# A change to a kernel

A Trainium2 kernel in raw Bass. Each change is traced through the code before it is run; then its result is given, and at the end why.

## The inputs

From the reference program:

~~~python
D_MODEL = 2048
BATCH = 1
SEQ = 256
DEPTH = 2
D_MIX = D_MODEL
EPS = 1e-6
SWA_HEAD_DIM = 64
SWA_HEADS = D_MIX // 2 // SWA_HEAD_DIM
SWA_KV_HEADS = 4
SWA_GROUP = SWA_HEADS // SWA_KV_HEADS
SWA_WIDTH = SWA_HEADS * SWA_HEAD_DIM
SWA_KV_WIDTH = SWA_KV_HEADS * SWA_HEAD_DIM
WINDOW = 128
ROT_DIM = SWA_HEAD_DIM // 4
ROPE_THETA = 500000.0
SG_WIDTH = D_MIX // 4
SG_GROUPS = 8
SG_GROUP_DIM = SG_WIDTH // SG_GROUPS
SG_CHUNK = 128
GLA_HEADS = 4
GLA_WIDTH = D_MIX // 4
GLA_DV = GLA_WIDTH // GLA_HEADS
GLA_DK = GLA_DV // 2
GLA_KEY_WIDTH = GLA_HEADS * GLA_DK
GLA_GATE_RANK = 16
GLA_GATE_TAU = 16.0
GLA_CHUNK = 64
IN_SIZES = (SWA_WIDTH, SWA_KV_WIDTH, SWA_KV_WIDTH,
            SG_WIDTH, SG_WIDTH,
            GLA_KEY_WIDTH, GLA_KEY_WIDTH, GLA_WIDTH,
            GLA_GATE_RANK,
            D_MIX)
IN_PROJ_WIDTH = SWA_WIDTH + 2 * SWA_KV_WIDTH + 2 * SG_WIDTH + 2 * GLA_KEY_WIDTH + GLA_WIDTH + GLA_GATE_RANK + D_MIX
CHUNK = 64
Q_BLOCK = 128
HA = 8
HB = 4
def setup_inputs(seed=0):
    out = dict(first_inputs(seed))
    for name, value in second_inputs(seed + 1).items():
        if name != "x":
            out[name + "_2"] = value
    return out
def setup_inputs(seed=0):
    import zlib
    import numpy as np
    out = dict(_drawn_inputs(seed))
    spreads = {}
    factors = {'swa_sinks': 7.861,
     'sg_ln_g': 6.328,
     'sg_ln_b': 8.0,
     'gla_b_gate': 3.141,
     'gla_norm_g': 2.973,
     'attn_norm_2': 3.655,
     'q_a_norm_2': 8.0,
     'kv_a_norm_2': 8.0,
     'lambda_q1_2': 7.929,
     'lambda_q2_2': 3.064,
     'lambda_k2_2': 3.648,
     'diff_subln_2': 5.616,
     'rel_bias_2': 7.268,
     'final_norm_2': 2.797}
    for name, (base, spread) in spreads.items():
        noise = np.random.default_rng([zlib.crc32(name.encode()), seed]).standard_normal(out[name].shape)
        drawn = base * np.exp(spread * noise) if base else spread * noise
        out[name] = __import__('jax').numpy.asarray(drawn.astype(out[name].dtype))
    for name, factor in factors.items():
        out[name] = (out[name] * factor).astype(out[name].dtype)
    return out
~~~

## The kernel

This version passes the check below. Parts that the changes do not touch are left out, as marked.

~~~python
from contextlib import ExitStack
import math
import numpy as np
import concourse.bass as bass
from concourse import mybir
F32 = mybir.dt.float32
F32R = mybir.dt.float32r
I32 = mybir.dt.int32
ACT = mybir.ActivationFunctionType
ALU = mybir.AluOpType
AX = mybir.AxisListType
P = 128
TOK = 2
D = 2048
KC = D // P
DEPTH = 2
# ... lines 17 to 21 left out
COLS = 512
HD = 64
QH, KVH = 16, 4
C_Q, C_K, C_V, C_SU, C_SV, C_CQ, C_CK, C_CV, C_CG, C_Z = 0, 1024, 1280, 1536, 2048, 2560, 2816, 3072, 3584, 3600
W1 = 5648
SGG, SGD = 8, 64
GH, GDK, GDV, RANK = 4, 64, 128, 16
LEVELS = 7
HALF = 8
C_CQ2, C_CKV, C_KR, C_QB, C_KB, C_VB, C_QC, C_KC, C_VC = 0, 384, 512, 576, 1088, 1600, 2112, 2624, 3136
W2 = 3648
HA, NOPE, ROPE, VA = 8, 128, 64, 128
# ... lines 34 to 85 left out
        return self.n[sem.name]
    def so_far(self, sem):
        return self.n.get(sem.name, 0)
class Job:
# ... lines 90 to 95 stand in the diff
        self.groups = [(k, min(per, chunks - k)) for k in range(0, chunks, per)]
def build(nc, io):
    ctx = ExitStack()
    with ctx:
# ... lines 100 to 119 left out
        hT_hi = sb("hT_hi", [P, KC, 2 * P], F32R)
        hT_lo = sb("hT_lo", [P, KC, 2 * P], F32R)
# ... lines 122 to 129 left out
        cols1 = sb("cols1", [P, DEPTH, 90])
        mod = sb("mod", [P, DEPTH, 3 * KC])
        cols2 = sb("cols2", [P, DEPTH, 36])
        c_col = sb("c_col", [P, KC])
        minus_half = sb("minus_half", [P, 8])
        stat = sb("stat", [P, 64])
# ... lines 136 to 145 left out
        proj = A1("proj", [P, TOK, W1])
# ... lines 147 to 150 left out
        hcol = A1("hcol", [P, KC])
        gcol = A1("gcol", [P, KC])
# ... lines 153 to 170 left out
        sgw = A1("sgw", [P, SGG, P])
        sgln = A1("sgln", [P, 2, COLS])
        gq = A1k("gq", [P, 2, 2, 2 * P])
        qlev = A1k("qlev", [P, 2, 2, 2 * P])
# ... lines 175 to 180 stand in the diff
        A2 = Area(work_at)
        proj2 = A2("proj2", [P, TOK, W2])
        qm = A2("qm", [P, TOK, HA * (NOPE + ROPE)])
# ... lines 184 to 186 left out
        probs2 = A2("probs2", [P, 2, COLS])
# ... lines 188 to 208 left out
        junk_m = A2m("junk_m", [P, COLS])
# ... lines 210 to 215 left out
        ps = ctx.enter_context(nc.psum_tensor("ps", [P, 8, COLS], F32))
        def sem(name):
            return ctx.enter_context(nc.semaphore(name))
        raw_landed = [sem(f"raw_landed{i}") for i in range(RAW_SLOTS)]
        class S:
# ... lines 221 to 228 left out
            act_evacuated = sem("act_evacuated")
            dve_evacuated = sem("dve_evacuated")
# ... lines 231 to 242 left out
            rstd_ready = sem("rstd_ready")
# ... lines 244 to 253 left out
            xn_ready = sem("xn_ready")
            y_ready = sem("y_ready")
            x_ready = sem("x_ready")
# ... lines 257 to 267 left out
        jobs = {}
# ... lines 269 to 273 left out
        mod_sums = {}
        mod_end = {}
# ... lines 276 to 279 left out
        def plan(job, mods=(), num=0, den=1):
            job.L, job.T = state["L"], state["T"]
            job.E = state[job.evac]
            n = job.tiles * len(job.groups)
            for q in range(n):
                i, (k0, cnt) = q // len(job.groups), job.groups[q % len(job.groups)]
                c0 = job.col0 + i * job.width
                loads.append((job.w[k0 * P:(k0 + cnt) * P, c0:c0 + job.width], cnt, job.width))
                group_at.append(len(loads) - 1)
                L = state["L"]
                for _ in range((q + 1) * num // den - q * num // den):
                    if mods:
                        l, t, g = mods.pop(0)
                        mods_after.setdefault(L, []).append(mod_group(l, t, g))
                        if g == MOD_GROUPS - 1:
                            mod_sums[L + 1] = (l, t)
                state["L"] += 1
            state["T"] += job.tiles
            state[job.evac] += job.tiles
            jobs[job.name] = job
            order.append(job)
        MOD_TILES = 3 * D // COLS
        MOD_GROUPS = KC // 2
        hT = (hT_hi, hT_lo)
        mods_first = [mod_group(0, t, g) for t in range(8) for g in range(MOD_GROUPS)]
        mods = [(0, t, g) for t in range(8, MOD_TILES) for g in range(MOD_GROUPS)]
        for l in range(DEPTH):
            w = io["w_in"][l]
            if l + 1 < DEPTH:
                mods += [(l + 1, t, g) for t in range(MOD_TILES) for g in range(MOD_GROUPS)][:8 * MOD_GROUPS]
# ... lines 310 to 328 stand in the diff
                plan(Job(f"up{l}{h}", io["w_up_2"][l], KC, UPC, COLS, hT, col0=h * UPC))
                plan(Job(f"down{l}{h}", io["w_down_2"][l, h * UPC:(h + 1) * UPC], UPC // P, D, COLS,
                         (uT_hi, uT_lo), evac="dve"))
        def each_group(jobs_):
            for job in jobs_:
                for i in range(job.tiles):
                    for j in range(len(job.groups)):
                        yield job, i, j, job.L + i * len(job.groups) + j
        def count(jobs_):
            return sum(job.tiles * len(job.groups) for job in jobs_) + 1
        def take(steps, k):
            for _ in range(k):
                next(steps)
        def finish(steps):
            for _ in steps:
                pass
        def share(total, slots):
            return [(s + 1) * total // slots - s * total // slots for s in range(slots)]
        def interleave(wide, total, mixer, slots):
            for k in share(total, slots):
                take(wide, k)
                next(mixer)
            finish(mixer)
        def bank(job, i, t):
            return 2 * ((job.T + i) % 2) + t
# ... lines 354 to 366 left out
        def repeat(ap, times):
            return ap.unsqueeze(1).broadcast_to([ap.shape[0], times, ap.shape[-1]])
# ... lines 369 to 403 left out
        GLA_SLOTS = 3 + LEVELS + 1 + 3
        MIX1_SLOTS = 1 + swa.slots() + 3 + GLA_SLOTS
# ... lines 406 to 411 left out
        def rstd_value(l, k):
            return 4 * DEPTH + 4 * l + k + 1
        def x_complete(eng, l, half):
            if half == 1:
                eng.wait_ge(S.dve_evacuated, jobs[f"oc{l}"].E + 4)
            elif l:
                eng.wait_ge(S.dve_evacuated, jobs[f"down{l - 1}1"].E + 4)
            else:
                eng.wait_ge(S.x_ready, 4 * DEPTH)
        @block.sync
        def _(sp):
            sp.dma_start(c_col[:], io["c"]).then_inc(S.const_landed, 16)
            sp.dma_start(cst[:], io["const"]).then_inc(S.const_landed, 16)
            sp.dma_start(cols1[:], io["cols1"]).then_inc(S.const_landed, 16)
            sp.dma_start(x[:], io["x"][0].rearrange("(t p) n -> p t n", p=P)).then_inc(S.x_landed, 16)
            for G, (src, cnt, width) in enumerate(loads):
# ... lines 428 to 430 left out
                dst = raw[:, slot, 0:cnt * width].rearrange("p (c n) -> p c n", c=cnt)
                sp.dma_start(dst, src.rearrange("(c p) n -> p c n", p=P)).then_inc(raw_landed[slot], 16)
# ... lines 433 to 437 left out
        def _(pool):
            n = Tally()
            def rsqrt(cnt, at=0):
                pool.wait_ge(S.var_ready, n(S.var_ready))
                pool.tensor_tensor(stat[:, 8 + at:8 + at + cnt], stat[:, at:at + cnt], minus_half[:, 0:cnt], ALU.pow
                                   ).then_inc(S.rstd_ready, 1)
            pool.memset(minus_half[:], -0.5).then_inc(S.pool_step, 1)
            pool.wait_ge(S.pool_step, 1)
            for dst, src in ((cols2[:], io["cols2"]), (stat[:, 32:34].bitcast(I32), io["positions"]),
# ... lines 447 to 450 left out
                pool.dma_start(dst, src).then_inc(S.small_landed, 16)
            for l in range(DEPTH):
                if l:
                    pool.wait_ge(S.x_ready, 4 * l)
# ... lines 455 to 459 left out
                for lev in range(1, LEVELS + 2):
                    pool.wait_ge(S.gla_q, n(S.gla_q))
                    pool.tensor_tensor(klev[:, lev % 2], glf[:, lev % 2], gq[:, 1], ALU.mult).then_inc(S.gla_k, 1)
# ... lines 463 to 477 left out
            pool.wait_ge(S.dve_evacuated, jobs["down11"].E + 4)
# ... lines 479 to 481 left out
        def _(act):
            n = Tally()
            def link(ins):
                ins.then_inc(S.act_step, 1)
                act.wait_ge(S.act_step, n(S.act_step))
            def hi(job, j, L):
                G = group_at[L]
                act.wait_ge(raw_landed[G % RAW_SLOTS], 16 * (G // RAW_SLOTS + 1))
                if L >= SPLIT_SLOTS:
                    act.wait_ge(S.group_multiplied, L - SPLIT_SLOTS + 1)
                w = job.groups[j][1] * job.width
                act.activation(w_hi[:, L % SPLIT_SLOTS, 0:w], raw[:, G % RAW_SLOTS, 0:w], ACT.Copy
# ... lines 494 to 502 stand in the diff
                    for t in range(TOK):
                        a = act.activation(u_nat[:, i % 2, t], ps[:, bank(job, i, t)], ACT.Relu, scale=stat[:, 8 + t:9 + t])
                        a.then_inc(S.act_evacuated if t else S.act_step, 1)
                    act.wait_ge(S.act_step, n(S.act_step))
                    act.wait_ge(S.act_evacuated, job.E + i + 1)
# ... lines 508 to 521 stand in the diff
                        link(act.activation(probs[:, t], src, ACT.Square, accum_out=stat[:, 16 + 4 * t + i:17 + 4 * t + i]))
                    elif kind == "uq":
                        dst, scale = qm[:, t, c:c + job.width], stat[:, 12 + t:13 + t]
# ... lines 525 to 530 stand in the diff
                n(S.act_step)
            def split_bank(dst, b, scale=None, bias=None):
                act.wait_ge(S.act_bank_filled, n(S.act_bank_filled))
                u = n(S.lhs_hi) - 1
                if u >= 2:
                    act.wait_ge(S.lhs_ready, u - 1)
                src = ps[:, 6 + (n.so_far(S.act_bank_filled) - 1) % 2]
                if scale is None:
                    act.activation(hf[:, u % 2].rearrange("p c n -> p (c n)"), src, ACT.Copy).then_inc(S.act_bank_drained, 1)
                    act.wait_ge(S.act_bank_drained, n.so_far(S.act_bank_filled))
                else:
                    for c in range(2):
                        k = 2 * b + c
                        kw = {"bias": bias[:, k:k + 1]} if bias is not None else {}
                        a = act.activation(hf[:, u % 2, c], src[:, c * 2 * P:(c + 1) * 2 * P],
                                           ACT.Identity if kw else ACT.Copy, scale=scale[:, k:k + 1], **kw)
# ... lines 547 to 549 left out
                act.activation(dst[:, 2 * b:2 * b + 2].rearrange("p c n -> p (c n)"),
                               hf[:, u % 2].rearrange("p c n -> p (c n)"), ACT.Copy).then_inc(S.lhs_hi, 1)
            def square_sums(i, src, junk):
                for t in range(TOK):
# ... lines 554 to 564 stand in the diff
                        if j == 0:
                            split_bank(lead[0], at, *lead[1:])
                    hi(job, j, L)
                    if lead and job is first and i == 0 and j + 1 < len(job.groups):
                        split_bank(lead[0], at + j + 1, *lead[1:])
                    last = len(job.groups) - 1
# ... lines 571 to 584 stand in the diff
                b = 6 + (n.so_far(S.act_bank_filled) - 1) % 2
                act.activation(dst, ps[0:dst.shape[0], b, 0:width], ACT.Copy, scale=scale).then_inc(S.act_bank_drained, 1)
            def attention(m):
                for i, (dst, sources, rows) in enumerate(m.prep):
                    bank_copy(dst, len(sources) * P)
# ... lines 590 to 627 left out
            def mixers1(l):
                yield
                yield from attention(swa)
                for _ in range(3):
                    yield
                yield from gla(l)
            def mla_steps(l):
                act.wait_ge(S.lam_in, l + 1)
                act.activation(stat[:, 48:50], stat[:, 48:50], ACT.Exp).then_inc(S.lam_exp, 1)
# ... lines 637 to 650 left out
            act.wait_ge(S.x_landed, 16)
            for l in range(DEPTH):
                for i in range(D // COLS):
                    if l:
# ... lines 655 to 678 stand in the diff
                    act.wait_ge(S.squares_ready, n(S.squares_ready))
                finish(steps)
                act.wait_ge(S.rstd_ready, rstd_value(l, 1))
                finish(wide([q, k], (cT_hi, cols2[:, l, 32:36])))
                steps = wide([r])
                interleave(steps, count([r]), mla_steps(l), 1 + mla.slots())
                finish(steps)
                oa, ob, oc_ = (jobs[f"{name}{l}"] for name in ("oa", "ob", "oc"))
# ... lines 687 to 695 stand in the diff
            def link(ins):
                ins.then_inc(S.dve_step, 1)
                dve.wait_ge(S.dve_step, n(S.dve_step))
            def lo(job, j, L):
                dve.wait_ge(S.hi_ready, L + 1)
                w, s = job.groups[j][1] * job.width, L % SPLIT_SLOTS
                dve.tensor_tensor(w_lo[:, s, 0:w], raw[:, group_at[L] % RAW_SLOTS, 0:w], w_hi[:, s, 0:w].bitcast(F32),
                                  ALU.subtract).then_inc(S.group_read, 1)
            def evacuate(job, i):
                dve.wait_ge(S.group_multiplied, tile_multiplied(job, i))
                if job.E + i:
                    dve.wait_ge(S.dve_evacuated, job.E + i)
# ... lines 708 to 712 left out
                a.then_inc(S.dve_evacuated, 1)
            def dve_bank():
                u = n(S.dve_bank_filled)
                dve.wait_ge(S.dve_bank_filled, u)
                return 4 + (u - 1) % 2
            def drained(ins):
                ins.then_inc(S.dve_bank_drained, 1)
                dve.wait_ge(S.dve_bank_drained, n(S.dve_bank_drained))
# ... lines 721 to 733 left out
            def mod_out(l, t):
                b = dve_bank()
                drained(dve.tensor_tensor(mod[:, l, 4 * t:4 * t + 4], ps[:, b, 0:4],
                                          cols1[:, l, 16 + 4 * t:20 + 4 * t], ALU.add))
            def wide(jobs_, lead=None):
                first, prev = jobs_[0], None
                for job, i, j, L in each_group(jobs_):
                    if lead and job is first and i == 0:
                        at = job.lhs0 // 2
                        if j == 0:
                            split_bank(*lead, at)
                    lo(job, j, L)
                    if lead and job is first and i == 0 and j + 1 < len(job.groups):
                        split_bank(*lead, at + j + 1)
                    if L in mod_sums:
                        mod_out(*mod_sums[L])
                    for m in mods_after.get(L, ()):
                        mod_product(*m)
                    last = len(job.groups) - 1
                    if j == min(1, last) and prev:
                        evacuate(*prev)
                    if job.kind == "up" and i and j == 7:
                        turned(i - 1)
                    if job.kind == "down" and i == 0 and j == 7:
                        turned(UPC // COLS - 1)
                    if j == last:
                        prev = (job, i) if job.evac == "dve" else None
                    yield
                if prev:
                    evacuate(*prev)
                yield
# ... lines 765 to 770 left out
            def turned(i):
                for half in range(2):
# ... lines 773 to 775 left out
                    dve.tensor_scalar(h_, ps[:, b], 1.0, None, ALU.mult).then_inc(S.uT_ready, 1)
                    dve.wait_ge(S.uT_ready, n(S.uT_ready))
                    drained(dve.tensor_tensor(l_, ps[:, b], h_.bitcast(F32), ALU.subtract))
# ... lines 779 to 785 left out
            def x_variance():
                dve.wait_ge(S.squares_ready, n(S.squares_ready, 2 * D // COLS))
# ... lines 788 to 791 left out
            def rstd():
                dve.wait_ge(S.rstd_ready, n.so_far(S.var_ready))
# ... lines 794 to 811 left out
            def softmax(m, l, g):
# ... lines 813 to 823 left out
                drained(a)
# ... lines 825 to 831 left out
            def out(m, g):
# ... lines 833 to 841 left out
                if m is not dif:
                    drained(dve.tensor_tensor(m.out(t, hs), o, spread(rec, m.dv), ALU.mult))
# ... lines 844 to 851 left out
                drained(a)
            def rotation1(l):
                dve.wait_ge(S.act_evacuated, jobs[f"in{l}"].E + 3)
                heads = QH + KVH
                tmp = [v.rearrange("p (h n) -> p h n", h=heads) for v in turned_tmp]
                for t in range(TOK):
                    qk = proj[:, t, 0:heads * HD].rearrange("p (h d) -> p h d", d=HD)
                    cos, sin = repeat(cs1[:, 0, t], heads), repeat(cs1[:, 1, t], heads)
                    link(rotate(lambda a, b: qk[:, :, a:b], cos, sin, HALF, tmp))
                for t in range(TOK):
                    k = proj[:, t, C_K:C_V].rearrange("p (h d) -> p h d", d=HD).unsqueeze(2).broadcast_to([P, KVH, 2, HD])
                    r = dve.tensor_copy(keys2[t].rearrange("p (h a d) -> p h a d", h=KVH, a=2), k)
                r.then_inc(S.rotated, 1)
# ... lines 865 to 871 stand in the diff
                    a = dve.tensor_scalar(stat[:, t:t + 1], stat[:, 25 + 2 * t:26 + 2 * t], EPS, None, ALU.add)
                    if t == 0:
                        link(a)
                a.then_inc(S.var_ready, 1)
                n(S.var_ready)
                for half in range(2):
                    b = dve_bank()
                    drained(dve.tensor_tensor(sgwT[:, 4 * half:4 * half + 4], ps[:, b].rearrange("p (g t) -> p g t", g=4),
                                              repeat(K["tril"], 4), ALU.mult))
# ... lines 881 to 890 left out
                for half in range(2):
# ... lines 892 to 899 left out
                    drained(a)
# ... lines 901 to 913 left out
            def consume(lev):
                for t in range(TOK if lev <= LEVELS else 1):
                    b = dve_bank()
                    if lev <= LEVELS:
                        drained(dve.copy_predicated(pairs[:, t].rearrange("p (h n) -> p h n", h=GH),
                                                    repeat(levels[:, lev], GH),
                                                    ps[:, b].rearrange("p (h n) -> p h n", h=GH)))
                    else:
                        drained(dve.tensor_copy(pairs[:, 2], ps[:, b]))
            def gla(l):
# ... lines 924 to 926 left out
                drained(dve.tensor_scalar(glx[:, 1], ps[:, b, 2 * P:4 * P], cols1[:, l, 73:74], None, ALU.add))
# ... lines 928 to 941 left out
                for lev in range(1, LEVELS + 2):
                    dve.wait_ge(S.gla_factor, n(S.gla_factor))
                    dve.tensor_tensor(qlev[:, lev % 2], glf[:, lev % 2], gq[:, 0], ALU.mult).then_inc(S.gla_q, 1)
# ... lines 945 to 951 left out
                for t in range(TOK):
                    b = dve_bank()
                    drained(dve.tensor_copy(oc[:, t * COLS:(t + 1) * COLS], ps[:, b]))
# ... lines 955 to 965 left out
            def mixers1(l):
                yield from rotation1(l)
                yield from attention(swa, l)
                yield from spatial(l)
                yield from gla(l)
            def mla_steps(l):
                dve.wait_ge(S.rows_landed, rows_value(2, l, "first"))
                link(dve.tensor_tensor(lamt[:], lam4[:, 0:2], lam4[:, 2:4], ALU.mult))
                dve.tensor_reduce(stat[:, 48:50], lamt[:], AX.X, ALU.add).then_inc(S.lam_in, 1)
                dve.wait_ge(S.act_evacuated, jobs[f"ukv{l}"].E + 4)
# ... lines 976 to 987 left out
            def dif_steps(l, lam_init):
# ... lines 989 to 998 left out
                for t in range(TOK):
                    link(dve.tensor_tensor(yd[t], yd[t], spread(stat[:, 8 + 4 * t:12 + 4 * t], P), ALU.mult))
                    dve.scalar_tensor_tensor(out=yd[t], in0=yd[t], scalar=1.0 - lam_init, in1=repeat(subln[:], 4),
                                             op0=ALU.mult, op1=ALU.mult).then_inc(S.yd_ready, 1)
                yield
            def chk_steps(l):
                for half in range(2):
                    b = dve_bank()
                    drained(dve.tensor_tensor(bias_c[:, 2 * half:2 * half + 2], ps[:, b].rearrange("p (h k) -> p h k", h=2),
# ... lines 1008 to 1037 left out
            for l in range(DEPTH):
                dve.scalar_tensor_tensor(out=hcol[:], in0=mod[:, l, KC:2 * KC], scalar=1.0, in1=cols1[:, l, 0:KC],
                                         op0=ALU.add, op1=ALU.mult).then_inc(S.hcol_ready, 1)
                x_variance()
                rstd()
                for i in range(D // COLS):
                    for t in range(TOK):
# ... lines 1045 to 1054 stand in the diff
                    y = proj[:, :, C_Z + at0:C_Z + at0 + w]
                    dve.tensor_tensor(y, y, proj[:, :, c:c + w], ALU.mult).then_inc(S.y_ready, 1)
                def diagonal(i):
                    for k in range(4):
# ... lines 1059 to 1090 stand in the diff
                finish(wide([q, k], (cT_hi, cT_lo)))
                interleave(wide([r]), count([r]), mla_steps(l), 1 + mla.slots())
                dve.wait_ge(S.lam_exp, l + 1)
                a = dve.tensor_scalar(stat[:, 52:53], stat[:, 48:49], stat[:, 49:50], lam_init, ALU.subtract, ALU.add)
                a.then_inc(S.mla_done, 1)
                dve.wait_ge(S.mla_done, l + 1)
                oa, ob, oc_ = (jobs[f"{name}{l}"] for name in ("oa", "ob", "oc"))
# ... lines 1098 to 1105 stand in the diff
            for t in range(TOK):
                dve.scalar_tensor_tensor(out=fout[:, t], in0=x[:, t], scalar=stat[:, 8 + t:9 + t], in1=frow[:],
                                         op0=ALU.mult, op1=ALU.mult).then_inc(S.final_ready, 1)
        @block.tensor
        def _(pe):
# ... lines 1111 to 1116 left out
            def dve_bank():
                u = n(S.dve_bank_filled) - 1
                if u >= 2:
                    pe.wait_ge(S.dve_bank_drained, u - 1)
                return 4 + u % 2
# ... lines 1122 to 1130 left out
            def multiply(job, i, j, L):
                hi, lo = job.lhs
                T = job.T + i
                if j == 0 and T >= 2:
                    before = next(b for b in order if b.T <= T - 2 < b.T + b.tiles)
                    pe.wait_ge(S.act_evacuated if before.evac == "act" else S.dve_evacuated,
                               before.E + T - 2 - before.T + 1)
                pe.wait_ge(S.group_read, group_at[L] + 1)
# ... lines 1139 to 1150 left out
            def mod_total(l, t, G):
                pe.wait_ge(S.group_read, G + 1)
                b = dve_bank()
                for j in range(4):
                    for a in range(2):
                        mm = pe.matmul(ps[:, b, j:j + 1], acc[:, t % 2, a, j * P:(j + 1) * P],
                                       K["ones"][:, 0:1], start=a == 0, stop=a == 1)
                mm.then_inc(S.dve_bank_filled, 1)
            def turn_u(i):
                pe.wait_ge(S.u_ready, n(S.u_ready))
                for c0 in (0, 2):
                    b = dve_bank()
                    for a in range(4):
                        c = c0 + a // 2
# ... lines 1165 to 1176 stand in the diff
                        if j == 0:
                            turn(0)
# ... lines 1179 to 1186 stand in the diff
                for job, i, j, L in each_group(jobs_):
                    if lead and job is jobs_[0] and i == 0:
                        pe.wait_ge(S.lhs_ready, n(S.lhs_ready))
                    if (job.kind == "up" and i or job.kind == "down" and i == 0) and j == 4:
                        turn_u((i - 1) % (UPC // COLS))
                    if job.kind == "down" and i == 0 and j in (0, 14):
                        dve_done()
                    multiply(job, i, j, L)
                    yield
                yield
# ... lines 1197 to 1199 left out
            def together(fill, product, k):
                for _ in range(k):
                    both(fill, product, 1)
            def interleave_pe(fill, product, total, mixer, slots):
                for k in share(total, slots):
                    take(fill, k)
                    next(mixer)
                    take(product, k)
                finish(mixer)
# ... lines 1209 to 1241 left out
            def spatial(l):
# ... lines 1243 to 1252 left out
                for half in range(2):
                    b = dve_bank()
                    for j in range(4):
                        g = 4 * half + j
                        mm = pe.matmul(ps[:, b, j * P:(j + 1) * P].rearrange("p (n c) -> p n c", n=TOK), sgwT[:, g],
                                       proj[:, :, C_SV + g * SGD:C_SV + (g + 1) * SGD], start=True, stop=True)
# ... lines 1259 to 1265 stand in the diff
                act_done()
                transposes([proj[:, t, C_CK + kt * P:C_CK + (kt + 1) * P] for kt in range(2) for t in range(TOK)])
                b = dve_bank()
                for kt in range(2):
                    mm = pe.matmul(ps[:, b, kt * 2 * P:(kt + 1) * 2 * P], gup[:, l, kt * P:(kt + 1) * P], cgT[:],
# ... lines 1271 to 1308 left out
            def mixers1(l):
                yield
                pe.wait_ge(S.rotated, n(S.rotated))
                yield from attention(swa)
                yield from spatial(l)
                yield from gla(l)
# ... lines 1315 to 1322 left out
            def chk_steps(l):
                pe.wait_ge(S.rows_landed, rows_value(2, l))
                for half in range(2):
                    b = dve_bank()
                    pe.matmul(ps[:, b], K["flip"], bias_c[:, 2 * half:2 * half + 2].rearrange("p h k -> p (h k)"),
                              start=True, stop=True).then_inc(S.dve_bank_filled, 1)
                yield
                yield from attention(chk)
            pe.wait_ge(S.const_landed, 48)
            pe.wait_ge(S.small_landed, 16 * 6)
# ... lines 1333 to 1355 stand in the diff
                dve_done()
                oa, ob, oc_ = (jobs[f"{name}{l}"] for name in ("oa", "ob", "oc"))
                interleave_pe(fills([oa], lambda c, t: y_mla[:, t, c * P:(c + 1) * P]), products([oa], lead=True), count([oa]),
                              dif_steps(l), dif.slots() + 2)
                pe.wait_ge(S.yd_ready, TOK * (l + 1))
                interleave_pe(fills([ob], lambda c, t: proj2[:, t, C_QB + c * P:C_QB + (c + 1) * P]),
                              products([ob], lead=True), count([ob]), chk_steps(l), 1 + chk.slots())
# ... lines 1363 to 1369 stand in the diff
           "gla_w_gate_up", "gla_norm_g", "w_in_2", "w_uq_2", "w_ukv_2", "w_o_2", "w_up_2", "w_down_2",
           "diff_subln_2", "final_norm_2")
def columns(v):
# ... lines 1373 to 1397 left out
~~~

## The check

Each version is built for the chip and then run in the instruction-level simulator with its race detector on. The run must end, and the outputs must be finite and agree with the reference within bounds. A version can fail by a data race, a semaphore race, a deadlock, NaN or inf, wrong values, a read of memory that it has not written, or a refusal by the build. The simulator fills memory that was never written with NaN and refuses most reads of bytes that still belong to an earlier tile.

## Change 1, to the kernel above

~~~diff
--- before.py
+++ after.py
@@ -90,6 +90,7 @@
     def __init__(self, name, w, chunks, ncols, width, lhs, col0=0, lhs0=0, evac="act"):
         self.name, self.w, self.chunks, self.width, self.lhs = name, w, chunks, width, lhs
         self.kind = name.rstrip("01")
+        self.layer = int(name[len(self.kind)])
         self.tiles = ncols // width
         self.col0, self.lhs0, self.evac = col0, lhs0, evac
         per = max(1, GROUP // width) if width >= 256 else chunks
@@ -175,6 +176,7 @@
         klev = A1k("klev", [P, 2, 2, 2 * P])
         pairs = A1k("pairs", [P, 3, COLS])
         xn = proj
+        gp = [proj[:, i // 2, D + i % 2 * COLS:D + (i % 2 + 1) * COLS] for i in range(4)]
         out_sb = proj
         oc = gle[:, :, :, :].rearrange("p a b n -> p (a b n)")
         osq = glf[:, :, :, :].rearrange("p a b n -> p (a b n)")
@@ -310,19 +312,18 @@
             else:
                 mods += [(l, t, g) for t in range(8, MOD_TILES) for g in range(MOD_GROUPS)]
             plan(Job(f"in{l}", w, KC, 3 * COLS, COLS, hT), mods, 1, 1)
-            plan(Job(f"rest{l}", w, KC, 4 * COLS, COLS, hT, col0=3 * COLS), mods, 6, 8)
-            plan(Job(f"cg{l}", w, KC, RANK, RANK, hT, col0=C_CG))
+            plan(Job(f"rest{l}", w, KC, C_Z - 3 * COLS, (C_Z - 3 * COLS) // 6, hT, col0=3 * COLS), mods, 1, 2)
             plan(Job(f"z{l}", w, KC, D, COLS, hT, col0=C_Z), mods, 6, 8)
             plan(Job(f"out{l}", io["w_out"][l], KC, D, COLS, hT), mods, 1, 1)
             assert not mods
         for l in range(DEPTH):
             w = io["w_in_2"][l]
-            plan(Job(f"c2{l}", w, KC, COLS, COLS, hT))
-            plan(Job(f"kr{l}", w, KC, ROPE, ROPE, hT, col0=C_KR))
-            plan(Job(f"in2{l}", w, KC, COLS, COLS, hT, col0=C_QB))
+            tile = W2 // 8
+            plan(Job(f"c2{l}", w, KC, 2 * tile, tile, hT))
+            plan(Job(f"in2{l}", w, KC, tile, tile, hT, col0=2 * tile))
             plan(Job(f"uq{l}", io["w_uq_2"][l], 3, HA * (NOPE + ROPE), COLS, (cT_hi, cT_lo)))
             plan(Job(f"ukv{l}", io["w_ukv_2"][l], 1, HA * (NOPE + VA), COLS, (cT_hi, cT_lo), lhs0=3))
-            plan(Job(f"rest2{l}", w, KC, W2 - C_KB, COLS, hT, col0=C_KB))
+            plan(Job(f"rest2{l}", w, KC, 5 * tile, tile, hT, col0=3 * tile))
             for name, k0, cnt in (("oa", 0, 8), ("ob", 8, 4), ("oc", 12, 4)):
                 plan(Job(f"{name}{l}", io["w_o_2"][l, k0 * P:(k0 + cnt) * P], cnt, D, COLS, hT, lhs0=k0, evac="dve"))
             for h in range(2):
@@ -494,9 +495,11 @@
                                ).then_inc(S.hi_ready, 1)
             def evacuate(job, i):
                 act.wait_ge(S.group_multiplied, tile_multiplied(job, i))
-                kind = job.kind
+                kind, l = job.kind, job.layer
                 if kind == "up":
-                    l, h = int(job.name[-2]), int(job.name[-1])
+                    h = int(job.name[-1])
+                    if h == 0 and i == 0:
+                        act.wait_ge(S.rstd_ready, rstd_value(l, 3))
                     done = 2 * job.tiles * (2 * l + h)
                     if i >= 2 or done:
                         act.wait_ge(S.uT_ready, done + 2 * max(i - 1, 0))
@@ -508,14 +511,23 @@
                     u = u_nat[:, i % 2].rearrange("p t n -> p (t n)")
                     act.activation(u, u, ACT.Square).then_inc(S.u_ready, 1)
                     return
+                if kind in ("in", "rest"):
+                    c0, c1 = job.col0 + i * job.width, job.col0 + (i + 1) * job.width
+                    pieces = [(max(c0, a), min(c1, b), g) for a, b, g in ((0, C_SU, False), (C_SU, C_CQ, True), (C_CQ, C_Z, False))
+                              if max(c0, a) < min(c1, b)]
+                    pieces = [(t, *piece) for t in range(TOK) for piece in pieces]
+                    for k, (t, a, b, g) in enumerate(pieces):
+                        ins = act.activation(proj[:, t, a:b], ps[:, bank(job, i, t), a - c0:b - c0],
+                                             ACT.Gelu_apprx_tanh if g else ACT.Copy)
+                        if k < len(pieces) - 1:
+                            link(ins)
+                    ins.then_inc(S.act_evacuated, 1)
+                    return
                 for t in range(TOK):
                     src = ps[:, bank(job, i, t), 0:job.width]
                     c = job.col0 + i * job.width
                     f, scale = ACT.Copy, 1.0
-                    if kind in ("in", "rest", "cg"):
-                        dst = proj[:, t, c:c + job.width]
-                        f = ACT.Gelu_apprx_tanh if C_SU <= c < C_CQ else ACT.Copy
-                    elif kind == "z":
+                    if kind == "z":
                         dst, f = proj[:, t, c:c + job.width], ACT.Silu
                     elif kind == "out":
                         dst = out_sb[:, t, c:c + job.width]
@@ -525,6 +537,8 @@
                     elif kind == "ukv":
                         dst, scale = kv[:, t, c:c + job.width], stat[:, 14 + t:15 + t]
                     else:
+                        if kind == "c2" and i == 0:
+                            act.wait_ge(S.rstd_ready, rstd_value(l, 0))
                         dst, scale = proj2[:, t, c:c + job.width], stat[:, 8 + t:9 + t]
                     a = act.activation(dst, src, f, scale=scale)
                     a.then_inc(S.act_evacuated if t else S.act_step, 1)
@@ -554,11 +568,11 @@
                     act.activation(junk, src[:, t, i * COLS:(i + 1) * COLS], ACT.Square,
                                    accum_out=stat[:, 16 + 4 * t + i:17 + 4 * t + i]).then_inc(S.squares_ready, 1)
                     act.wait_ge(S.squares_ready, n(S.squares_ready))
+            def squares_of(job, i, junk):
+                act.wait_ge(S.dve_evacuated, job.E + i + 1)
+                square_sums(i, x, junk)
             def wide(jobs_, lead=None, junk=None):
                 first, prev = jobs_[0], None
-                def squares_of(i):
-                    act.wait_ge(S.dve_evacuated, jobs_[-1].E + i + 1)
-                    square_sums(i, x, junk)
                 for job, i, j, L in each_group(jobs_):
                     if lead and job is first and i == 0:
                         at = job.lhs0 // 2
@@ -571,14 +585,12 @@
                     if j == min(1, last) and prev:
                         evacuate(*prev)
                     if junk is not None and job is jobs_[-1] and i and j == min(3, last):
-                        squares_of(i - 1)
+                        squares_of(job, i - 1, junk)
                     if j == last:
                         prev = (job, i) if job.evac == "act" else None
                     yield
                 if prev:
                     evacuate(*prev)
-                if junk is not None:
-                    squares_of(3)
                 yield
             def bank_copy(dst, width=COLS, scale=1.0):
                 act.wait_ge(S.act_bank_filled, n(S.act_bank_filled))
@@ -655,24 +667,27 @@
                         act.wait_ge(S.x_ready, 4 * (l - 1) + i + 1)
                     square_sums(i, x, probs[:, 0])
                 act.wait_ge(S.hcol_ready, l + 1)
-                a, b, c, z, o = (jobs[f"{name}{l}"] for name in ("in", "rest", "cg", "z", "out"))
-                steps = wide([a, b, c, z], (hT_hi, hcol, mod[:, l]))
+                a, b, z, o = (jobs[f"{name}{l}"] for name in ("in", "rest", "z", "out"))
+                steps = wide([a, b, z], (hT_hi, hcol, mod[:, l]))
                 take(steps, count([a]) - 1 + 2)
-                interleave(steps, count([b, c, z]) - 2, mixers1(l), MIX1_SLOTS)
+                interleave(steps, count([b, z]) - 2, mixers1(l), MIX1_SLOTS)
                 finish(steps)
                 finish(wide([o], (hT_hi,)))
             for l in range(DEPTH):
-                x_complete(act, l, 0)
                 if l == 0:
                     act.wait_ge(S.small_landed, 16 * 6)
+                a, b, q, k, r = (jobs[f"{name}{l}"] for name in ("c2", "in2", "uq", "ukv", "rest2"))
+                steps = wide([a, b], (hT_hi, cols2[:, l, 0:KC]))
+                take(steps, 2)
+                if l == 0:
                     for i in range(D // COLS):
+                        act.wait_ge(S.x_ready, 4 * (DEPTH - 1) + i + 1)
                         square_sums(i, x, probs2[:, 0])
-                act.wait_ge(S.rstd_ready, rstd_value(l, 0))
-                a, b, c, q, k, r = (jobs[f"{name}{l}"] for name in ("c2", "kr", "in2", "uq", "ukv", "rest2"))
-                steps = wide([a, b, c], (hT_hi, cols2[:, l, 0:KC]))
-                take(steps, count([a, b]) - 1 + 2)
+                else:
+                    squares_of(jobs[f"down{l - 1}1"], 3, probs2[:, 0])
+                take(steps, count([a]) - 1)
                 act.wait_ge(S.act_step, n.so_far(S.act_step))
-                act.wait_ge(S.act_evacuated, b.E + 1)
+                act.wait_ge(S.act_evacuated, a.E + 2)
                 for j, (t, c0, c1) in enumerate(((0, C_CQ2, C_CKV), (1, C_CQ2, C_CKV), (0, C_CKV, C_KR), (1, C_CKV, C_KR))):
                     act.activation(kv[:, 0, 0:c1 - c0], proj2[:, t, c0:c1], ACT.Square, accum_out=stat[:, 4 + j:5 + j]
                                    ).then_inc(S.squares_ready, 1)
@@ -687,9 +702,12 @@
                 interleave(wide([oa], (hT_hi,)), count([oa]), dif_steps(), dif.slots() + 2)
                 interleave(wide([ob], (hT_hi,)), count([ob]), chk_steps(), 1 + chk.slots())
                 finish(wide([oc_], (hT_hi,), junk=probs2[:, 0]))
-                act.wait_ge(S.rstd_ready, rstd_value(l, 3))
-                finish(wide([jobs[f"{name}{l}{h}"] for h in range(2) for name in ("up", "down")],
-                            (hT_hi, cols2[:, l, KC:2 * KC]), junk=junk_m[:]))
+                steps = wide([jobs[f"{name}{l}{h}"] for h in range(2) for name in ("up", "down")],
+                             (hT_hi, cols2[:, l, KC:2 * KC]), junk=junk_m[:])
+                take(steps, 2)
+                squares_of(oc_, 3, probs2[:, 0])
+                finish(steps)
+            squares_of(jobs["down11"], 3, junk_m[:])
         @block.vector
         def _(dve):
             n = Tally()
@@ -865,7 +883,7 @@
                 yield
             def spatial(l):
                 v = proj[:, :, C_SV:C_SV + COLS]
-                dve.wait_ge(S.act_evacuated, jobs[f"rest{l}"].E + 2)
+                dve.wait_ge(S.act_evacuated, jobs[f"rest{l}"].E + 3)
                 for t in range(TOK):
                     link(dve.bn_stats(bn[:, t], v[:, t]))
                     link(dve.bn_aggr(stat[:, 24 + 2 * t:26 + 2 * t], bn[:, t]))
@@ -1045,10 +1063,10 @@
                         k = slice(i * COLS, (i + 1) * COLS)
                         a = dve.tensor_scalar(xn[:, t, k], x[:, t, k], stat[:, 8 + t:9 + t], None, ALU.mult)
                     a.then_inc(S.xn_ready, 1)
-                a, b, c, z, o = (jobs[f"{name}{l}"] for name in ("in", "rest", "cg", "z", "out"))
-                steps = wide([a, b, c, z], (hT_hi, hT_lo))
+                a, b, z, o = (jobs[f"{name}{l}"] for name in ("in", "rest", "z", "out"))
+                steps = wide([a, b, z], (hT_hi, hT_lo))
                 take(steps, count([a]) - 1 + 2)
-                interleave(steps, count([b, c, z]) - 2, mixers1(l), MIX1_SLOTS)
+                interleave(steps, count([b, z]) - 2, mixers1(l), MIX1_SLOTS)
                 finish(steps)
                 dve.wait_ge(S.act_evacuated, jobs[f"z{l}"].E + 4)
                 for at0, c, w in ((0, C_Q, 1024), (1024, C_SU, COLS), (1536, C_CV, COLS)):
@@ -1059,32 +1077,45 @@
                         a = dve.tensor_scalar(diag[i % 2][:, k * P:(k + 1) * P], ident, gcol[:, 4 * i + k:4 * i + k + 1],
                                               None, ALU.mult)
                     a.then_inc(S.diag_ready, 1)
+                dve.wait_ge(S.y_ready, 3 * (l + 1))
+                link(dve.tensor_tensor(gcol[:], mod[:, l, 2 * KC:3 * KC], cols1[:, l, 74:90], ALU.mult))
                 steps = wide([o], (hT_hi, hT_lo))
-                take(steps, 16)
-                link(dve.tensor_tensor(gcol[:], mod[:, l, 2 * KC:3 * KC], cols1[:, l, 74:90], ALU.mult))
+                take(steps, 8)
                 diagonal(0)
-                diagonal(1)
+                for i in range(D // COLS):
+                    take(steps, 1)
+                    if i + 1 < D // COLS:
+                        diagonal(i + 1)
+                    b = dve_bank()
+                    drained(dve.tensor_copy(gp[i], ps[:, b]))
+                def times_gp(i):
+                    dve.wait_ge(S.act_evacuated, o.E + i + 1)
+                    v = out_sb[:, :, i * COLS:(i + 1) * COLS]
+                    return dve.tensor_tensor(v, v, repeat(gp[i], TOK), ALU.mult)
+                for i in range(3):
+                    take(steps, 8 if i else 0)
+                    if i:
+                        times_gp(i - 1)
+                take(steps, 3)
+                times_gp(2)
                 finish(steps)
-                dve.wait_ge(S.act_evacuated, o.E + 4)
+                link(times_gp(3))
                 sum_tiles()
                 rstd()
                 for i in range(D // COLS):
-                    b = dve_bank()
                     k = slice(i * COLS, (i + 1) * COLS)
                     for t in range(TOK):
-                        a = dve.scalar_tensor_tensor(out=out_sb[:, t, k], in0=out_sb[:, t, k], scalar=stat[:, 8 + t:9 + t],
-                                                     in1=ps[:, b], op0=ALU.mult, op1=ALU.mult)
-                    drained(a)
-                    dve.tensor_tensor(x[:, :, k], x[:, :, k], out_sb[:, :, k], ALU.add).then_inc(S.x_ready, 1)
-                    if i + 2 < D // COLS:
-                        diagonal(i + 2)
+                        a = dve.scalar_tensor_tensor(out=x[:, t, k], in0=out_sb[:, t, k], scalar=stat[:, 8 + t:9 + t],
+                                                     in1=x[:, t, k], op0=ALU.mult, op1=ALU.add)
+                    a.then_inc(S.x_ready, 1)
                 dve.wait_ge(S.x_ready, 4 * (l + 1))
             for l in range(DEPTH):
                 lam_init = 0.8 - 0.6 * math.exp(-0.3 * l)
+                a, b, q, k, r = (jobs[f"{name}{l}"] for name in ("c2", "in2", "uq", "ukv", "rest2"))
+                steps = wide([a, b], (hT_hi, hT_lo))
+                take(steps, 2)
                 x_variance()
-                a, b, c, q, k, r = (jobs[f"{name}{l}"] for name in ("c2", "kr", "in2", "uq", "ukv", "rest2"))
-                steps = wide([a, b, c], (hT_hi, hT_lo))
-                take(steps, count([a, b]) - 1 + 2)
+                take(steps, count([a]) - 1)
                 dve.wait_ge(S.squares_ready, n(S.squares_ready, 4))
                 variance([(4, 6, C_CKV), (6, 8, C_KR - C_CKV)])
                 finish(steps)
@@ -1098,8 +1129,10 @@
                 interleave(wide([oa], (hT_hi, hT_lo)), count([oa]), dif_steps(l, lam_init), dif.slots() + 2)
                 interleave(wide([ob], (hT_hi, hT_lo)), count([ob]), chk_steps(l), 1 + chk.slots())
                 finish(wide([oc_], (hT_hi, hT_lo)))
+                steps = wide([jobs[f"{name}{l}{h}"] for h in range(2) for name in ("up", "down")], (hT_hi, hT_lo))
+                take(steps, 2)
                 x_variance()
-                finish(wide([jobs[f"{name}{l}{h}"] for h in range(2) for name in ("up", "down")], (hT_hi, hT_lo)))
+                finish(steps)
             x_variance()
             rstd()
             dve.wait_ge(S.rows_landed, 16 * (ROWS1 * DEPTH + ROWS2 * DEPTH + 1))
@@ -1165,12 +1198,17 @@
                         mm = pe.transpose(ps[:, b, a * P:(a + 1) * P], u_nat[:, i % 2, a % 2, c * P:(c + 1) * P], ident)
                     mm.then_inc(S.dve_bank_filled, 1)
             def fills(jobs_, lead=None):
+                kind, l = jobs_[0].kind, jobs_[0].layer
                 def turn(b):
-                    if b == 0 or jobs_[0].kind == "out":
-                        if jobs_[0].kind == "out":
-                            pe.wait_ge(S.y_ready, 3 * int(jobs_[0].name[-1]) + (1, 1, 1, 1, 2, 2, 3, 3)[b])
-                    if jobs_[0].kind == "in":
-                        pe.wait_ge(S.xn_ready, 4 * int(jobs_[0].name[-1]) + b // 2 + 1)
+                    if kind == "out":
+                        pe.wait_ge(S.y_ready, 3 * l + (1, 1, 1, 1, 2, 2, 3, 3)[b])
+                    elif kind == "in":
+                        pe.wait_ge(S.xn_ready, 4 * l + b // 2 + 1)
+                    elif kind == "c2" and l == 0:
+                        pe.wait_ge(S.x_ready, 4 * (DEPTH - 1) + b // 2 + 1)
+                    elif kind in ("c2", "up"):
+                        last = jobs[f"down{l - 1}1" if kind == "c2" else f"oc{l}"]
+                        pe.wait_ge(S.dve_evacuated, last.E + b // 2 + 1)
                     transposes([lead(c, t) for c in (2 * b, 2 * b + 1) for t in range(TOK)])
                 for job, i, j, L in each_group(jobs_):
                     if lead and job is jobs_[0] and i == 0:
@@ -1179,8 +1217,7 @@
                         if j + 1 < len(job.groups):
                             turn(j + 1)
                     if L in mod_sums:
-                        l, t = mod_sums[L]
-                        mod_total(l, t, mod_end[l, t])
+                        mod_total(*mod_sums[L], mod_end[mod_sums[L]])
                     yield
                 yield
             def products(jobs_, lead=False):
@@ -1259,7 +1296,7 @@
                     mm.then_inc(S.dve_bank_filled, 1)
                 yield
             def gla(l):
-                pe.wait_ge(S.act_evacuated, jobs[f"cg{l}"].E + 1)
+                pe.wait_ge(S.act_evacuated, jobs[f"rest{l}"].E + 6)
                 transposes([proj[:, t, C_CG:C_CG + RANK] for t in range(TOK)], RANK)
                 transposes([proj[:, t, C_CQ + kt * P:C_CQ + (kt + 1) * P] for kt in range(2) for t in range(TOK)])
                 yield
@@ -1333,23 +1370,25 @@
             for t in range(8):
                 mod_total(0, t, mod_end[0, t])
             for l in range(DEPTH):
-                a, b, c, z, o = (jobs[f"{name}{l}"] for name in ("in", "rest", "cg", "z", "out"))
-                fill = fills([a, b, c, z], lambda c, t: xn[:, t, c * P:(c + 1) * P])
-                product = products([a, b, c, z], lead=True)
+                a, b, z, o = (jobs[f"{name}{l}"] for name in ("in", "rest", "z", "out"))
+                fill = fills([a, b, z], lambda c, t: xn[:, t, c * P:(c + 1) * P])
+                product = products([a, b, z], lead=True)
                 together(fill, product, count([a]) - 1 + 2)
-                interleave_pe(fill, product, count([b, c, z]) - 2, mixers1(l), MIX1_SLOTS)
+                interleave_pe(fill, product, count([b, z]) - 2, mixers1(l), MIX1_SLOTS)
                 finish(product)
                 fill, product = fills([o], lambda c, t: proj[:, t, C_Z + c * P:C_Z + (c + 1) * P]), products([o], lead=True)
-                together(fill, product, count([o]))
+                together(fill, product, 8)
                 for i in range(D // COLS):
+                    take(fill, 1)
                     pe.wait_ge(S.diag_ready, n(S.diag_ready))
                     b = dve_bank()
                     pe.matmul(ps[:, b], K["ones"], diag[i % 2], start=True, stop=True).then_inc(S.dve_bank_filled, 1)
+                    take(product, 1)
+                together(fill, product, count([o]) - 12)
             for l in range(DEPTH):
-                x_complete(pe, l, 0)
-                a, b, c, q, k, r = (jobs[f"{name}{l}"] for name in ("c2", "kr", "in2", "uq", "ukv", "rest2"))
+                a, b, q, k, r = (jobs[f"{name}{l}"] for name in ("c2", "in2", "uq", "ukv", "rest2"))
                 x_chunk = lambda c, t: x[:, t, c * P:(c + 1) * P]
-                together(fills([a, b, c], x_chunk), products([a, b, c], lead=True), count([a, b, c]))
+                together(fills([a, b], x_chunk), products([a, b], lead=True), count([a, b]))
                 together(fills([q, k], lambda c, t: proj2[:, t, c * P:(c + 1) * P]), products([q, k], lead=True), count([q, k]))
                 interleave_pe(fills([r]), products([r]), count([r]), mla_steps(), 1 + mla.slots())
                 pe.wait_ge(S.act_evacuated, r.E + r.tiles)
@@ -1363,7 +1402,6 @@
                 dve_done()
                 together(fills([oc_], lambda c, t: proj2[:, t, C_QC + c * P:C_QC + (c + 1) * P]),
                          products([oc_], lead=True), count([oc_]))
-                x_complete(pe, l, 1)
                 mlp = [jobs[f"{name}{l}{h}"] for h in range(2) for name in ("up", "down")]
                 together(fills(mlp, x_chunk), products(mlp, lead=True), count(mlp))
 _INPUTS = ("x", "w_mod", "w_in", "w_out", "swa_sinks", "sg_w", "sg_ln_g", "sg_ln_b",
~~~

### Trace

**Step 1. Hunks in order.**
- `Job.layer`: the digit after the kind.
- `gp`: four [128, 512] views in `proj`, columns 2048..3071, two per token tile.
- Plan: `rest` becomes 6 tiles of 344 and absorbs `cg`. `c2`/`in2`/`rest2` become 2/1/5 tiles of 456 and absorb `kr`. Mod rates change.
- ACT `evacuate`: rstd waits move into it, and `in`/`rest` evacuate in pieces.
- ACT `squares_of`: lifted out of `wide`; the last tile is squared later.
- ACT main: x-squares follow two steps of the next job list.
- DVE `spatial`: waits `rest.E + 3`.
- DVE out stage: gate products saved in `gp`, with the final x update fused.
- DVE second stage: `x_variance` after two steps.
- PE `fills`: per-tile waits replace `x_complete`; `gla` waits `rest.E + 6`; diagonal matmuls interleave with `out`.

**Step 2. Names.** "in20".rstrip("01") is "in2", and index 3 gives layer 0. "c21" gives "c2" and 1; "down11" gives "down" and 1. `kind in ("in", "rest")` excludes "in2" and "rest2", which take the else branch with scale `stat[:, 8 + t]`.

**Step 3. Widths.** (3600-1536)/6 = 344 and 3648/8 = 456. MOD_GROUPS and the DVE's `j == 7` indicate two chunks per group at width 512, so GROUP appears to be 1024. Then 1024//344 and 1024//456 are both 2, giving 8 groups per tile, with 688 and 912 columns inside a slot. Both widths fit one 512-column bank.

Mods for layer 0: 24 (in) + 24 (48 at 1/2) + 24 (32 at 6/8) + 24 of out's 32 = 96 = 32 + 64. Layer 1 has 32, so `assert not mods` holds. The gate part (t 8..11) is the first 32, finished inside `rest`, before the earlier `gcol` line.

**Step 4. Pieces.** Tile 2 of `rest` is 2224..2568: Gelu on 2224..2560, Copy on 2560..2568, PSUM columns 0..336 and 336..344. All pieces but the last are linked, and the last raises `act_evacuated` once per tile. `link` tallies each `act_step`, so skipping the trailing `n(S.act_step)` is right. C_SV..2560 needs tiles 1 and 2, so E+3 is right. C_CG ends at 3600 = tile 5, so E+6 is right.

**Step 5. Can PE block at `gla` before tile 5 is multiplied?** `interleave_pe` runs the mixer before that slot's products. Let A be swa's slot count; there are 18 + A slots and 48+32+1-2 = 79 steps. Before gla's first slot (index A+4), PE has done 2 + (A+4)*79//(18+A) products and needs 48. A = 16 gives 2+46 = 48, enough. ACT needs 50 steps taken (z j = 1): 2 + 21*79//34 = 50. A below 16 would hang.

The swa slot count is in left-out lines. The printed shapes give 1024 query columns and 512 doubled key columns over two token tiles, 24 transposes, six banks of prep. Sixteen heads over 512-wide score banks add many more. That points above 16, though the number is not printed. Spatial needs only about A = 6. This stays a residual risk.

Each DVE slot also needs SPLIT_SLOTS to cover its steps: 79/(18+A) is 2 or 3. SPLIT_SLOTS is left out.

**Step 6. Dve-bank order in `out`.** PE: eight fill/product pairs, then per i: fill 8+i (perhaps `mod_total`), diagonal matmul i, product 8+i. DVE: eight steps, `diagonal(0)`, then per i: step 8+i (perhaps `mod_out`), `diagonal(i+1)`, bank for i, drained copy. The bank sequences agree.

Does `diag_ready` cycle? PE waits for i after product 7+i. DVE issues `diagonal(i)` after step 7+i, whose hi needs only earlier products. For i = 3, `diagonal(3)` came at i = 2. Buffer `diag[(i+1) % 2]` was last read by matmul i-1, and DVE consumed that bank before rewriting. PE's remaining count is 33-12 = 21.

**Step 7. `gp` bytes.** Columns 2048..3071 held SV, CQ and CK. PE transposes and matmuls there precede the third `y`, because y's CV product uses gla's result, and `dve.wait_ge(S.y_ready, 3 * (l + 1))` stands before the writes. The gating reads 1536..2047, 0..1023 and 3072..3583, none of it in `gp`. `out_sb` takes 0..2047, so it is disjoint as well. Each `gp` write is `drained` before use.

**Step 8. `times_gp`.** Steps done: 12, 20, 28, 31. `times_gp(0)` at 20 needs ACT step 9; `times_gp(1)` at 28 needs step 17; `times_gp(2)` at 31 needs step 25. Products 0..23 are available, so nothing cycles. The squares come from `src` in PSUM before `act_evacuated`, so scaling `out_sb` in place does not alter the norm. x + out·g·rstd equals the former sum. `link(times_gp(3))`, then `sum_tiles` and `rstd`, precede the reads.

**Step 9. Early start of c2, layer 0.** PE turn b waits x_ready 4+b//2+1; chunks 2b and 2b+1 lie in tile b//2. ACT then squares tile i under the same count, writing `probs2[:, 0]` while DVE may still read `out_sb`.

Do those overlap? `proj2` is 29184 bytes and `qm` 12288, so `probs2` starts at least 41472 past `work_at`. `out_sb` ends 22592+8192 = 30784 into `proj`. If `proj` opens the area there is no overlap; whether anything precedes it is left out, as are the tiles before `probs2`, which push it further. Writing `stat[:, 16..]` while DVE reads `stat[:, 8 + t]` is disjoint, and `sum_tiles` has finished.

`proj2` itself is written only after `act.wait_ge(S.rstd_ready, rstd_value(l, 0))`, which follows `x_variance`, issued by DVE after its own x_ready wait. So `out_sb` is not overwritten early.

**Step 10. Rstd and squares counts.** ACT takes two steps, squares 8, then reaches the c2 evacuation at step 9. DVE takes two steps and waits for 8. No cycle. After 18 steps in all, c2's tile 1 is evacuated (in2 j = 1), matching `a.E + 2`. Four more squares follow, and DVE counts four. For oc and down11/down01, tiles 0..2 give 6 inside `wide`, and tile 3 gives 2 afterwards: 8 before each `x_variance`. The final `squares_of(jobs["down11"], 3, ...)` completes the last set.

**Step 11. hT reuse and early reads of x.** Splits for c2 and up overwrite `hT` only after PE transposes that follow the old products on the same queue. The Trainium skill's TensorE page says matmuls complete in program order, so `act_bank_filled` implies those reads ended. For `up`, turn b waits oc.E + b//2 + 1. DVE reaches tile 3's evacuation on finishing oc, without needing up. For c2 in layer 1 the same holds with down01. `probs2` as junk there follows down01.E + 4, so PE is done with `uT`.

**Step 12. Column regrouping.** c2 writes proj2 0..911, covering cq, ckv, kr and part of QB; in2 912..1367; rest2 1368..3647. PE still waits `r.E + r.tiles` before the differential stage. DVE's mla wait at ukv.E+4 follows every c2 and in2 tile.

**Step 13. Weighing.** No fault was found in the printed lines. The riskiest new access is ACT's junk write to `probs2` beside DVE's `out_sb` reads, closed by the byte offsets of step 9. The riskiest wait is gla's E+6, which depends on an unprinted slot count that the shapes suggest is ample. The forecast is a pass, with deadlock as the first alternative.

Verdict before the run: it passes the check (chance of passing: 77 in 100).

### Result

The version passed the check.

## Why change 1 passed

A near version deadlocked:

~~~text
DeadlockException: Deadlock detected!
simulate(): machine quiescent with 7 timeline(s) still parked — deadlock:
  Core 0: DVE waits for ACT, ACT waits for PE, PE waits for DVE.
  Core 0: DVE is stuck at I-8679 (TensorTensor, kernel.py:787): lhs_hi (Sem124) is 10 and must be >= 11. ACT I-3230 (Activation, kernel.py:564) would add 1, but comes 2 instructions after I-3227, where ACT is stuck; 73 more instructions would add to it.
[cut]
~~~

From that version to this one:

~~~diff
--- before.py
+++ after.py
@@ -1218,6 +1218,5 @@
                             turn(j + 1)
                     if L in mod_sums:
-                        l, t = mod_sums[L]
-                        mod_total(l, t, mod_end[l, t])
+                        mod_total(*mod_sums[L], mod_end[mod_sums[L]])
                     yield
                 yield
~~~

The easiest place to break is the new `kind, l = jobs_[0].kind, jobs_[0].layer` in `fills`. Its inner `turn` reads `l` when called, so any assignment to `l` in `fills` can change later waits. This rule is Python's, seen in the code.

The near version assigned `l, t = mod_sums[L]` there. Layer 0's list holds 32 groups for layer 0, then 64 for layer 1. `in`, `rest` and `z` take 24 each. The 72nd, (1, 4, 7), falls on `z`'s last group, so `mod_sums[L + 1]` is (1, 4) at `out`'s first group.

There `turn(0)` and `turn(1)` run with l = 0, then `l` becomes 1. The next `turn(2)` waits `y_ready` for 3·1 + 1 = 4, while layer 0 gives 3.

The message fits: `in` gives 8 of `lhs_hi` and `out`'s first two splits make 10; the 11th needs `turn(2)`. DVE waits for ACT, ACT for PE, PE for DVE. PE's own wait is in the cut part, so `y_ready` is likely the one.

`mod_total(*mod_sums[L], mod_end[mod_sums[L]])` binds no name, so `l` stays the job's layer. The old code was safe with the same assignment because `turn` took the layer from `jobs_[0].name[-1]`.

On a chip. No chip run of this version is shown, and a pass in the simulator leaves that open.

The trace in hindsight. The forecast was right. The trace did not reach the place that nearly broke: step 1 lists `fills` only as "per-tile waits replace `x_complete`", leaves out the rewritten `mod_total` call, and no step asks what `turn`'s `l` is bound to. Step 6 came nearest, with "perhaps `mod_total`", but compared only bank order.

The pass settles step 5's doubt as to the run: `gla`'s `rest.E + 6` did not hang, though the slot count and SPLIT_SLOTS are unprinted. Step 9 rested on the left-out start of the two areas; no race was reported there. Step 3 inferred GROUP as 1024 from printed uses.

To carry over. When a change moves a value into a variable of an enclosing generator that an inner function reads, look for every other assignment to that name in the generator, and run one trip past it with real values.
